# Expert turn epilogue: ordering of the output sums and of the two scatter-adds between ScalarE, VectorE and the Pool queue

A Trainium2 kernel in raw Bass, reviewed for correctness before it was run.

## The reference

~~~python
import jax, jax.numpy as jnp
from jax import lax
import numpy as np
D_MODEL = 1024
BATCH = 1
SEQ = 256
DEPTH = 2
DEC_BATCH = 8
DEC_SEQ = 8
PAST_LEN = 2048
PAGE_SIZE = 128
N_MEM = 256
D_A = 512
K_A = 31
D_B = 1024
K_B = 4
H_B = 8
BW_B = D_B // H_B
LRU_C = 8.0
D_C = 512
H_C = 4
DH_C = D_C // H_C
N_BRANCH = 3
D_IN = 2 * D_A + 2 * D_B + D_C + N_BRANCH * D_MODEL
SPLITS = (2 * D_A, 2 * D_A + D_B, 2 * D_A + 2 * D_B, 2 * D_A + 2 * D_B + D_C)
D_FF = 2816
N_EXPERTS = 8
TOP_K = 2
D_FF_E = 2816
N_DENSE = (DEPTH + 1) // 2
N_MOE = DEPTH // 2
ALPHA = (2.0 * DEPTH) ** 0.25
BETA = (8.0 * DEPTH) ** -0.25
LN_EPS = 1e-5
kernel_name = 'hybrid_conv_rglru_memxattn_decoder_step'
def layer_norm(x, g, b):
    xf = x.astype(jnp.float32)
    mu = jnp.mean(xf, axis=-1, keepdims=True)
    var = jnp.mean(jnp.square(xf - mu), axis=-1, keepdims=True)
    y = (xf - mu) * lax.rsqrt(var + LN_EPS) * g.astype(jnp.float32) + b.astype(jnp.float32)
    return y.astype(x.dtype)
def causal_depthwise_conv(x_full, w, b):
    c = x_full.shape[-1]
    y = lax.conv_general_dilated(x_full, w[:, None, :].astype(x_full.dtype), window_strides=(1,),
                                 padding='VALID', dimension_numbers=('NWC', 'WIO', 'NWC'),
                                 feature_group_count=c)
    return y + b
def rg_lru(x, h0, w_a, b_a, w_x, b_x, lam):
    bsz, t, _ = x.shape
    xh = x.reshape(bsz, t, H_B, BW_B)
    r = jax.nn.sigmoid(jnp.einsum('bthi,hij->bthj', xh, w_a).reshape(bsz, t, D_B) + b_a)
    i = jax.nn.sigmoid(jnp.einsum('bthi,hij->bthj', xh, w_x).reshape(bsz, t, D_B) + b_x)
    log_a = -LRU_C * r.astype(jnp.float32) * jax.nn.softplus(-lam.astype(jnp.float32))
    a = jnp.exp(log_a)
    u = jnp.sqrt(-jnp.expm1(2.0 * log_a)) * (i * x).astype(jnp.float32)
    u = u.at[:, 0].add(a[:, 0] * h0.astype(jnp.float32))
    def combine(left, right):
        return (left[0] * right[0], right[0] * left[1] + right[1])
    _, h = lax.associative_scan(combine, (a, u), axis=1)
    return h.astype(x.dtype), h[:, -1].astype(x.dtype)
def token_mixing(x, buf_a, buf_b, h0, mem_k, mem_v,
                 w_in, b_in, w_conv_a, b_conv_a, ln_a_g, ln_a_b, w_a_out,
                 w_conv_b, b_conv_b, w_rg_a, b_rg_a, w_rg_x, b_rg_x, lru_lambda, w_b_out,
                 w_c_out, w_mix_out):
    bsz, t, _ = x.shape
    z = x @ w_in + b_in
    z_a, z_b, z_g, q, z_m = jnp.split(z, SPLITS, axis=-1)
    u = z_a[..., :D_A] * jax.nn.sigmoid(z_a[..., D_A:])
    u_full = jnp.concatenate([buf_a, u], axis=1)
    c_a = causal_depthwise_conv(u_full, w_conv_a, b_conv_a)
    y_a = jax.nn.silu(layer_norm(c_a, ln_a_g, ln_a_b)) @ w_a_out
    xb_full = jnp.concatenate([buf_b, z_b], axis=1)
    c_b = causal_depthwise_conv(xb_full, w_conv_b, b_conv_b)
    h_seq, h_last = rg_lru(c_b, h0, w_rg_a, b_rg_a, w_rg_x, b_rg_x, lru_lambda)
    y_b = (h_seq * jax.nn.gelu(z_g)) @ w_b_out
    qh = q.reshape(bsz, t, H_C, DH_C)
    s = jnp.einsum('bthd,bmhd->bhtm', qh, mem_k, preferred_element_type=jnp.float32) * (DH_C ** -0.5)
    p = jax.nn.softmax(s, axis=-1)
    o = jnp.einsum('bhtm,bmhd->bthd', p.astype(x.dtype), mem_v).reshape(bsz, t, D_C)
    y_c = o @ w_c_out
    g = jax.nn.sigmoid(z_m).reshape(bsz, t, N_BRANCH, D_MODEL)
    merged = g[:, :, 0] * y_a + g[:, :, 1] * y_b + g[:, :, 2] * y_c
    return (merged @ w_mix_out, u_full[:, -(K_A - 1):], xb_full[:, -(K_B - 1):], h_last)
def swiglu(x, w_g, w_u, w_d):
    return (jax.nn.silu(x @ w_g) * (x @ w_u)) @ w_d
def moe_swiglu(x, w_router, b_router, w_gate, w_up, w_down):
    logits = (x @ w_router + b_router).astype(jnp.float32)
    top_v, top_i = lax.top_k(logits, TOP_K)
    probs = jax.nn.softmax(top_v, axis=-1)
    gates = jnp.sum(jax.nn.one_hot(top_i, N_EXPERTS, dtype=jnp.float32) * probs[..., None], axis=-2).astype(x.dtype)
    out = jnp.zeros_like(x)
    for e in range(N_EXPERTS):
        out = out + gates[..., e:e + 1] * swiglu(x, w_gate[e], w_up[e], w_down[e])
    return out
def setup_inputs(seed: int = 0) -> dict:
    key = jax.random.key(seed)
    ks = jax.random.split(key, 40)
    def nrm(k, shape, scale):
        return jax.random.normal(k, shape, jnp.float32) * scale
    u = jax.random.uniform(ks[20], (DEPTH, D_B), jnp.float32, minval=0.9, maxval=0.999)
    s = u ** (1.0 / LRU_C)
    lru_lambda = jnp.log(s) - jnp.log1p(-s)
    return {
        'x_prompt': nrm(ks[0], (BATCH, SEQ, D_MODEL), 1.0),
        'x_sample': nrm(ks[1], (DEC_BATCH, DEC_SEQ, D_MODEL), 1.0),
        'state_conv_a': nrm(ks[2], (DEPTH, DEC_BATCH, K_A - 1, D_A), 0.5),
        'state_conv_b': nrm(ks[3], (DEPTH, DEC_BATCH, K_B - 1, D_B), 1.0),
        'state_rglru': nrm(ks[4], (DEPTH, DEC_BATCH, D_B), 0.5),
        'cache_mem_k': nrm(ks[5], (DEPTH, DEC_BATCH, N_MEM, H_C, DH_C), 1.0),
        'cache_mem_v': nrm(ks[6], (DEPTH, DEC_BATCH, N_MEM, H_C, DH_C), 1.0),
        'mem_prompt': nrm(ks[7], (BATCH, N_MEM, D_MODEL), 1.0),
        'w_in': nrm(ks[8], (DEPTH, D_MODEL, D_IN), D_MODEL ** -0.5),
        'b_in': nrm(ks[9], (DEPTH, D_IN), 0.02),
        'w_conv_a': nrm(ks[10], (DEPTH, K_A, D_A), K_A ** -0.5),
        'b_conv_a': nrm(ks[11], (DEPTH, D_A), 0.02),
        'ln_a_g': 1.0 + nrm(ks[12], (DEPTH, D_A), 0.02),
        'ln_a_b': nrm(ks[13], (DEPTH, D_A), 0.02),
        'w_a_out': nrm(ks[14], (DEPTH, D_A, D_MODEL), D_A ** -0.5),
        'w_conv_b': nrm(ks[15], (DEPTH, K_B, D_B), K_B ** -0.5),
        'b_conv_b': nrm(ks[16], (DEPTH, D_B), 0.02),
        'w_rg_a': nrm(ks[17], (DEPTH, H_B, BW_B, BW_B), BW_B ** -0.5),
        'b_rg_a': nrm(ks[18], (DEPTH, D_B), 0.02),
        'w_rg_x': nrm(ks[19], (DEPTH, H_B, BW_B, BW_B), BW_B ** -0.5),
        'b_rg_x': nrm(ks[21], (DEPTH, D_B), 0.02),
        'lru_lambda': lru_lambda,
        'w_b_out': nrm(ks[22], (DEPTH, D_B, D_MODEL), D_B ** -0.5),
        'w_mem_kv': nrm(ks[23], (DEPTH, D_MODEL, 2 * D_C), D_MODEL ** -0.5),
        'w_c_out': nrm(ks[24], (DEPTH, D_C, D_MODEL), D_C ** -0.5),
        'w_mix_out': nrm(ks[25], (DEPTH, D_MODEL, D_MODEL), BETA * D_MODEL ** -0.5),
        'ln1_g': 1.0 + nrm(ks[26], (DEPTH, D_MODEL), 0.02),
        'ln1_b': nrm(ks[27], (DEPTH, D_MODEL), 0.02),
        'w_ff_gate': nrm(ks[28], (N_DENSE, D_MODEL, D_FF), D_MODEL ** -0.5),
        'w_ff_up': nrm(ks[29], (N_DENSE, D_MODEL, D_FF), D_MODEL ** -0.5),
        'w_ff_down': nrm(ks[30], (N_DENSE, D_FF, D_MODEL), BETA * D_FF ** -0.5),
        'w_router': nrm(ks[31], (N_MOE, D_MODEL, N_EXPERTS), D_MODEL ** -0.5),
        'b_router': nrm(ks[32], (N_MOE, N_EXPERTS), 0.01),
        'w_e_gate': nrm(ks[33], (N_MOE, N_EXPERTS, D_MODEL, D_FF_E), D_MODEL ** -0.5),
        'w_e_up': nrm(ks[34], (N_MOE, N_EXPERTS, D_MODEL, D_FF_E), D_MODEL ** -0.5),
        'w_e_down': nrm(ks[35], (N_MOE, N_EXPERTS, D_FF_E, D_MODEL), BETA * D_FF_E ** -0.5),
        'ln2_g': 1.0 + nrm(ks[36], (DEPTH, D_MODEL), 0.02),
        'ln2_b': nrm(ks[37], (DEPTH, D_MODEL), 0.02),
    }
def reference(x_prompt, x_sample, state_conv_a, state_conv_b, state_rglru, cache_mem_k, cache_mem_v,
              mem_prompt, w_in, b_in, w_conv_a, b_conv_a, ln_a_g, ln_a_b, w_a_out,
              w_conv_b, b_conv_b, w_rg_a, b_rg_a, w_rg_x, b_rg_x, lru_lambda, w_b_out,
              w_mem_kv, w_c_out, w_mix_out, ln1_g, ln1_b, w_ff_gate, w_ff_up, w_ff_down,
              w_router, b_router, w_e_gate, w_e_up, w_e_down, ln2_g, ln2_b):
    def run_layer(l, x, buf_a, buf_b, h0, mem_k, mem_v):
        mix, nb_a, nb_b, h_last = token_mixing(
            x, buf_a, buf_b, h0, mem_k, mem_v,
            w_in[l], b_in[l], w_conv_a[l], b_conv_a[l], ln_a_g[l], ln_a_b[l], w_a_out[l],
            w_conv_b[l], b_conv_b[l], w_rg_a[l], b_rg_a[l], w_rg_x[l], b_rg_x[l], lru_lambda[l], w_b_out[l],
            w_c_out[l], w_mix_out[l])
        x = layer_norm(ALPHA * x + mix, ln1_g[l], ln1_b[l])
        j = l // 2
        if l % 2 == 0:
            f = swiglu(x, w_ff_gate[j], w_ff_up[j], w_ff_down[j])
        else:
            f = moe_swiglu(x, w_router[j], b_router[j], w_e_gate[j], w_e_up[j], w_e_down[j])
        x = layer_norm(ALPHA * x + f, ln2_g[l], ln2_b[l])
        return x, nb_a, nb_b, h_last
    b_p = x_prompt.shape[0]
    n_mem = mem_prompt.shape[1]
    y_p = x_prompt
    y_s = x_sample
    p_conv_a, p_conv_b, p_h, p_mk, p_mv = [], [], [], [], []
    s_conv_a, s_conv_b, s_h = [], [], []
    for l in range(DEPTH):
        kv = mem_prompt @ w_mem_kv[l]
        mk = kv[..., :D_C].reshape(b_p, n_mem, H_C, DH_C)
        mv = kv[..., D_C:].reshape(b_p, n_mem, H_C, DH_C)
        zero_a = jnp.zeros((b_p, K_A - 1, D_A), x_prompt.dtype)
        zero_b = jnp.zeros((b_p, K_B - 1, D_B), x_prompt.dtype)
        zero_h = jnp.zeros((b_p, D_B), x_prompt.dtype)
        y_p, na, nb, nh = run_layer(l, y_p, zero_a, zero_b, zero_h, mk, mv)
        p_conv_a.append(na)
        p_conv_b.append(nb)
        p_h.append(nh)
        p_mk.append(mk)
        p_mv.append(mv)
        y_s, na, nb, nh = run_layer(l, y_s, state_conv_a[l], state_conv_b[l], state_rglru[l],
                                    cache_mem_k[l], cache_mem_v[l])
        s_conv_a.append(na)
        s_conv_b.append(nb)
        s_h.append(nh)
    return (y_p, y_s, jnp.stack(p_conv_a), jnp.stack(p_conv_b), jnp.stack(p_h), jnp.stack(p_mk), jnp.stack(p_mv),
            jnp.stack(s_conv_a), jnp.stack(s_conv_b), jnp.stack(s_h))
_drawn_inputs = setup_inputs
def setup_inputs(seed=0):
    import zlib
    import numpy as np
    out = dict(_drawn_inputs(seed))
    spreads = {}
    factors = {'b_conv_a': 3.523,
     'ln_a_g': 7.351,
     'ln_a_b': 5.709,
     'b_rg_a': 8.0,
     'b_rg_x': 7.439,
     'b_router': 6.237,
     'cache_mem_k': 3.426,
     'cache_mem_v': 2.96}
    for name, (base, spread) in spreads.items():
        noise = np.random.default_rng([zlib.crc32(name.encode()), seed]).standard_normal(out[name].shape)
        drawn = base * np.exp(spread * noise) if base else spread * noise
        out[name] = __import__('jax').numpy.asarray(drawn.astype(out[name].dtype))
    for name, factor in factors.items():
        out[name] = (out[name] * factor).astype(out[name].dtype)
    return out
~~~

## The kernel before

This version passed the check below.

Parts that the change does not touch are left out, as marked.

~~~python
from contextlib import ExitStack
import concourse.bass as bass
from concourse import mybir
F32 = mybir.dt.float32
F32R = mybir.dt.float32r
I32 = mybir.dt.int32
U32 = mybir.dt.uint32
ALU = mybir.AluOpType
ACT = mybir.ActivationFunctionType
AX = mybir.AxisListType
P = 128
DEPTH = 2
D = 1024
KT = D // P
SEQ, DEC, DSEQ = 256, 8, 8
NSAMP = DEC * DSEQ
T = SEQ + NSAMP
TOK = [0, 128, T - 128]
DUP = 64
N_MEM = 256
D_A, K_A = 512, 31
D_B, K_B = 1024, 4
D_C, H_C = 512, 4
JA, JB, JC = D_A // P, D_B // P, D_C // P
D_IN = 2 * D_A + 2 * D_B + D_C + 3 * D
D_FF = 2816
FT = D_FF // P
NE = 8
CAP = T // 2
CAP_B = CAP - P
NO_ROW = 4096
ALPHA = (2.0 * DEPTH) ** 0.25
EPS = 1e-5
QSCALE = float(P) ** -0.5
LN_STEPS = len(TOK)
HIST = 1 + JB + 2 + JA
SLOTS = 6
E_SLOTS = 11
SPLITS = 3
AHEAD = 2
UNIT = 1024
SBUF_FIRST, SBUF_END = 16512, 229344
BANKS = 8
TURN = (2, 0, 1)
MEAN_AFTER = 2
TAIL, HEAD = T, T + NSAMP
LAST = 3
SCORES = [0, 1, 2, 3, 8, 4, 5, 6, 7, 9]
BRANCHES = [(2, "yc"), (0, "ya"), (1, "yb")]
SEG_A = K_A - 1 + DSEQ
SEG_B = K_B - 1 + DSEQ
LEN_A = K_A - 1 + SEQ + DEC * SEG_A
LEN_B = K_B - 1 + SEQ + DEC * SEG_B
_c = 0
COL = {}
# ... lines 56 to 60 left out
NCOL = _c
PAIR = 2 * UNIT
CHUNKS = [[2 * j, 2 * j + 1] for j in range(5)] + [[FT // 2 - 1]]
NJ = len(CHUNKS)
POSITIONS = []
# ... lines 66 to 69 left out
NPOS = len(POSITIONS)
HI_A, HI_B, LO_B, LO_A = slice(0, P), slice(P, CAP), slice(CAP, CAP + CAP_B), slice(CAP + CAP_B, 2 * CAP)
BOTH_B, HI = slice(P, CAP + CAP_B), slice(0, CAP)
AT = {_key: _n for _n, _key in enumerate(POSITIONS)}
MID = 3 * len(CHUNKS[0])
SLOT_OF = [1, 2, 3, 4] + (NJ - 2) * [0, 1, 2, 3, 4, 5] + [1, 2, 3, 0, 5]
RING_ROW = {_s: _n for _n, _s in enumerate(dict.fromkeys(SLOT_OF))}
E_RING = 6
SPLIT_AHEAD, LOAD_AHEAD = 5, 10
BANK_G, BANK_U, BANK_T, BANK_X, BANK_D, BANK_DB = 0, 1, 2, 3, 4, 6
XT_TILES = [(BANK_G, 0, 3), (BANK_X, 3, 3), (BANK_U, 6, 2)]
# ... lines 81 to 92 left out
ZA_U, ZA_G, ZB, ZG, ZQ, ZM = 0, JA, 2 * JA, 2 * JA + JB, 2 * JA + 2 * JB, 2 * JA + 2 * JB + JC
# ... lines 94 to 96 left out
class Plan:
# ... lines 98 to 111 left out
    def step(self, closes=(), unit=None, split=False):
        self.steps += 1
        for key in closes:
            if key not in self.tiles:
                self.tile(*key)
# ... lines 117 to 122 left out
    def rows(self, l, name, n_units):
        for n in range(6):
            self.tile(l, name, n)
# ... lines 126 to 136 left out
def make_plan():
    p = Plan()
    for l in range(DEPTH):
# ... lines 140 to 147 left out
        for m in range(2):
            p.tile(l, "v", m)
# ... lines 150 to 152 left out
        for n in range(2):
            p.tile(l, "ss", n, bank=turns_of[n])
        for b in range(DEC):
            p.tile(l, "zb", b, bank=turns_of[2 + 2 * (b % 3)])
            p.tile(l, "ps", b, bank=turns_of[3 + 2 * (b % 3)])
# ... lines 158 to 165 left out
        for h in range(H_C):
            p.tile(l, "o", h)
        others = [(p.next_bank + n) % BANKS for n in range(4)]
        p.tile(l, "mean", 0, bank=others[0])
        for n in range(KT):
            p.tile(l, "g", 2, n, bank=others[(n + 1) % 4])
        p.tile(l, "var", 0, bank=others[(KT + 1) % 4])
# ... lines 173 to 206 left out
def trunk(nc, x0, x0T, chan, rows, hist, stream, router_w, router_b, experts,
# ... lines 208 to 211 left out
    with ExitStack() as ctx:
# ... lines 213 to 223 left out
        def sem(name):
            return ctx.enter_context(nc.semaphore(name))
        psum = ctx.enter_context(nc.psum_tensor("psum", [P, BANKS, 512], F32))
# ... lines 227 to 259 left out
        x_rows = nc.dram_tensor("x_rows", [T, D], F32, kind="Internal").ap()
        out_acc = nc.dram_tensor("out_acc", [T, D], F32, kind="Internal").ap()
        ARENA = 28248
# ... lines 263 to 331 left out
        ys_a = arena[:, off[0] - 1024:off[0]]
        gate_b = cut(512)
        sg_b = cut(512)
        ys_b = arena[:, off[0] - 1024:off[0]]
        h_b = cut(512)
        rows_a = cut(D)
        off[0] = 2 * E_RING * PAIR
        wr = cut(KT * NE, KT)
        brow = cut(NE)
        lgT = cut(T)
        lg = cut(3 * NE, 3)
        top = cut(3 * 8, 3)
        topf = cut(3 * 2, 3)
        gate2 = cut(3 * 2, 3)
        den = cut(3)
        m1 = cut(3 * NE, 3)
        m2 = cut(3 * NE, 3)
        hit = cut(3 * NE, 3)
        count = cut(NE)
        nmax = cut(2)
        rows_b = lnp[:, 0, :]
        zero = place("zero", [P, 512], lnp_at + 4 * (D + 3 * CAP), F32R)
        pick = lnp[:, 1, 0:3 * CAP].rearrange("p (t c) -> p t c", t=3)
        xe = place("xe", [P, KT, 2 * CAP], xth_at, F32R)
        hT = place("hT", [P, 2, 4, 2 * CAP], xtl_at, F32R)
        xT = place("xT", [P, KT, T], xtl_at)
        e_ring = place("e_ring", [P, E_RING, 2, UNIT], ring_at)
        eps_c = sb("eps_c", [P, 1])
        stats = sb("stats", [P, 3, 2, 6])
        mv = sb("mv", [P, 3, 4])
        lamw = sb("lamw", [P, 6, DEPTH, JB])
        topi = sb("topi", [P, 3, 8], U32)
        slot_full = [sem(f"slot_full{s}") for s in range(SLOTS)]
        e_full = [sem(f"e_full{s}") for s in range(E_RING)]
        hi_e, lo_e, mm_e = sem("hi_e"), sem("lo_e"), sem("mm_e")
        sig_done, gated_done, hid_done = sem("sig_done"), sem("gated_done"), sem("hid_done")
        ht_done, hth_done, htl_done = sem("ht_done"), sem("hth_done"), sem("htl_done")
        xt_done, xeh_done, xel_done = sem("xt_done"), sem("xeh_done"), sem("xel_done")
        idx_mm, idx_done, rows_landed = sem("idx_mm"), sem("idx_done"), sem("rows_landed")
        out_moved, ys_done, turn_done, scur_done = (sem("out_moved"), sem("ys_done"), sem("turn_done"),
                                                    sem("scur_done"))
        acc_back = [sem(f"acc_back{t}") for t in range(3)]
        x_scaled, acc_in, gate_cur, ys_sum = sem("x_scaled"), sem("acc_in"), sem("gate_cur"), sem("ys_sum")
        hb_ready, hb_sum = sem("hb_ready"), sem("hb_sum")
        fetch_begun, scatter_begun = sem("fetch_begun"), sem("scatter_begun")
        xc_ready = sem("xc_ready")
        mm_done = sem("mm_done")
        evac = [sem(f"evac{b}") for b in range(BANKS)]
        x_in, par_in = sem("x_in"), sem("par_in")
        xt_in = [sem("xt_in0"), sem("xt_in1")]
        memh_ready, meml_ready = sem("memh_ready"), sem("meml_ready")
        xtl_ready, xn_ready = sem("xtl_ready"), sem("xn_ready")
        oh_ready = sem("oh_ready")
        sah_ready, sal_ready = sem("sah_ready"), sem("sal_ready")
        hgh_ready, hgl_ready = sem("hgh_ready"), sem("hgl_ready")
        lo_moved = sem("lo_moved")
        mgh_ready, mgl_ready = sem("mgh_ready"), sem("mgl_ready")
        ln_in = sem("ln_in")
        hi_done, lo_done = sem("hi_done"), sem("lo_done")
        xth_ready = sem("xth_ready")
        dhh_ready, dhl_ready = sem("dhh_ready"), sem("dhl_ready")
        hist_in, hist_small_in = sem("hist_in"), sem("hist_small_in")
        router_in = sem("router_in")
        kv_out, tail_a_out, tail_b_out, h_out, y_out = (sem("kv_out"), sem("tail_a_out"), sem("tail_b_out"),
                                                        sem("h_out"), sem("y_out"))
        const_step, const_ready = sem("const_step"), sem("const_ready")
        hist_ready = sem("hist_ready")
        tails_ready = sem("tails_ready")
        htail_ready = sem("htail_ready")
        dve_step = sem("dve_step")
        dve_placed, act_placed = sem("dve_placed"), sem("act_placed")
        spl_exp, spl_ready = sem("spl_exp"), sem("spl_ready")
        spl_ask = sem("spl_ask")
        eps_ready, bn_done, sa_lin, mg_part = sem("eps_ready"), sem("bn_done"), sem("sa_lin"), sem("mg_part")
        lg_zero, pos_read = sem("lg_zero"), sem("pos_read")
        glu_done = sem("glu_done")
        conv_b_done = sem("conv_b_done")
        conv_a_tap = sem("conv_a_tap")
        negmax = sem("negmax")
        probs = sem("probs")
        dev_ready = sem("dev_ready")
        lna_norm, lna_sig, lna_done = sem("lna_norm"), sem("lna_sig"), sem("lna_done")
        a_ready, tanh_done = sem("a_ready"), sem("tanh_done")
        a2_ready, root_ready = sem("a2_ready"), sem("root_ready")
        h_ready, hg_ready = sem("h_ready"), sem("hg_ready")
        xg_ready = sem("xg_ready")
        nmr_ready = sem("nmr_ready")
        var_ready, std_ready, x_ready = sem("var_ready"), sem("std_ready"), sem("x_ready")
        top_ready, exp_ready = sem("top_ready"), sem("exp_ready")
# ... lines 421 to 450 left out
        def make_hi(act, u):
            q = plan.split[u]
            slot_wait(act, u)
            if q >= SPLITS:
                act.wait_ge(mm_done, split_steps[q - SPLITS])
            act.copy(wh[:, q % SPLITS, :], ring[:, u % SLOTS, :]).then_inc(hi_done, 1)
        def make_lo(dve, u):
            q = plan.split[u]
# ... lines 459 to 481 left out
        def expert_hi(act, m, i=0):
            e_landed(act, m, i)
            if before_in_slot(m) >= 0 or m >= SPLIT_AHEAD:
                act.wait_ge(mm_e, i * NPOS + max(before_in_slot(m) + 1, 1))
            act.copy(wph[:, SLOT_OF[m % NPOS], :], ring_place(m).rearrange("p u c -> p (u c)")).then_inc(hi_e, 1)
        def expert_lo(dve, m, i=0):
            dve.wait_ge(hi_e, i * NPOS + (m + 1))
# ... lines 489 to 503 left out
        def layer_norm_std(act, n, l=None, name=None, ahead=None):
            act.wait_ge(eps_ready, 1)
            act.activation(turn_top[0:1], ones[0:1, 0:1], ACT.Sqrt)
            if name:
                for c in range(2):
                    filled(act, l, name, 4 + c)
                    act.copy(lo_rows[DUP:P, 512 * c:512 * c + 512], bank(l, name, 4 + c)[0:DUP])\
                       .then_inc(lo_moved, 1)
            for m, t in enumerate(TURN):
# ... lines 513 to 523 left out
        def _(sp):
# ... lines 525 to 553 left out
            def free_after(i):
                for m in range(NPOS, NPOS + SPLIT_AHEAD):
                    sp.wait_ge(lo_e, i * NPOS + before_in_slot(m) + 1)
                    sp.sem_inc(e_full[SLOT_OF[m % NPOS]], 16)
            with sp.Fori(0, NE - 1) as i:
                expert(i, i, LOAD_AHEAD + NPOS)
# ... lines 560 to 582 left out
        def _(pool):
# ... lines 584 to 631 left out
                    emptied(pool, l, "zb", j)
                if l:
                    pool.wait_ge(tail_b_out, 16 * l)
                    pool.wait_ge(h_out, 16 * l)
                for j in range(JB):
                    pool.tensor_copy(tail_b[:, j, 0, :], zb[:, j, SEQ:SEQ + K_B - 1]).then_inc(tails_ready, 1)
                    pool.tensor_copy(tail_b[:, j, 1:9, :], seg_b(j, DSEQ, K_B - 1)).then_inc(tails_ready, 1)
                pool.wait_ge(tails_ready, 2 * (JA + JB) * (l + 1))
                pool.dma_start(o_b[l], tails[:, 0:216]).then_inc(tail_b_out, 16)
                pool.wait_ge(h_ready, 4 * (l + 1))
                pool.tensor_copy(tail_h[:, :, 0:1], cb[:, :, SEQ - 1:SEQ]).then_inc(htail_ready, 1)
                pool.tensor_copy(tail_h[:, :, 1:9], cb[:, :, SEQ + DSEQ - 1:T:DSEQ]).then_inc(htail_ready, 1)
                pool.wait_ge(htail_ready, 2 * (l + 1))
                pool.dma_start(o_h[l], tails[:, 216:288]).then_inc(h_out, 16)
                if l == DEPTH - 1:
                    pool.wait_ge(xn_ready, LN_STEPS * (2 * l + 1))
                    pool.dma_start(wr[:], router_w).then_inc(router_in, 16)
                    pool.dma_start(brow, router_b.partition_broadcast(P)).then_inc(router_in, 16)
                pool.wait_ge(x_ready, LN_STEPS * (2 * l + 1))
                if l < DEPTH - 1:
                    pool.dma_start(lnp[:], rows[l, 2:4].partition_broadcast(P)).then_inc(ln_in, 16)
            for t, r in ((0, 0), (1, 0), (2, DUP)):
                pool.dma_start(x_rows[TOK[t] + r:TOK[t] + P], x[r:P, t, :]).then_inc(out_moved, 16)
            pool.wait_ge(out_moved, 48)
            pool.wait_ge(xt_done, 3)
            for t in range(3):
                pool.tensor_scalar(x[:, t, :], x[:, t, :], ALPHA, None, ALU.mult).then_inc(x_scaled, 1)
            pool.wait_ge(x_scaled, 3)
            for t, r in ((0, 0), (1, 0), (2, DUP)):
                pool.dma_start(out_acc[TOK[t] + r:TOK[t] + P], x[r:P, t, :]).then_inc(acc_in, 16)
            def fetch(i):
                pool.wait_ge(idx_done, i + 1)
                pool.sem_inc(fetch_begun, 1)
                pool.indirect_dma_start(rows_a, None, x_rows, bass.IndirectOffsetOnAxis(ap=rows_in[:, 0:1], axis=0),
                                        bounds_check=T - 1, oob_is_err=False).then_inc(rows_landed, 16)
                pool.indirect_dma_start(rows_b[0:CAP_B], None, x_rows,
                                        bass.IndirectOffsetOnAxis(ap=rows_in[0:CAP_B, 1:2], axis=0),
                                        bounds_check=T - 1, oob_is_err=False).then_inc(rows_landed, 16)
            pool.wait_ge(acc_in, 48)
            pool.wait_ge(nv_ready, 1)
            nv = pool.value_load(nvi[0:1, 0:1], min_val=NE, max_val=2 * NE)
            with pool.Fori(0, nv) as i:
                fetch(i + 1)
                pool.wait_ge(ys_done, i * 2 + 2)
                pool.wait_ge(turn_done, i + 1)
                pool.wait_ge(scur_done, i + 1)
                pool.wait_ge(out_moved, i * 32 + 48)
                pool.sem_inc(scatter_begun, 1)
                pool.indirect_dma_start(out_acc, bass.IndirectOffsetOnAxis(ap=rows_out[:, 0:1], axis=0), ys_a, None,
                                        bounds_check=T - 1, oob_is_err=False, compute_op=ALU.add)\
                    .then_inc(out_moved, 16)
                pool.indirect_dma_start(out_acc, bass.IndirectOffsetOnAxis(ap=rows_out[0:CAP_B, 1:2], axis=0),
                                        ys_b[0:CAP_B], None,
                                        bounds_check=T - 1, oob_is_err=False, compute_op=ALU.add)\
                    .then_inc(out_moved, 16)
            pool.wait_ge(xt_done, nv * 3 + 3)
            pool.sem_inc(fetch_begun, 1)
            pool.dma_start(lnp[:], rows[DEPTH - 1, 2:4].partition_broadcast(P)).then_inc(ln_in, 16)
            pool.wait_ge(h_out, 16 * DEPTH)
            pool.wait_ge(kv_out, 32 * DEPTH)
            pool.wait_ge(tail_a_out, 16 * DEPTH)
            pool.wait_ge(tail_b_out, 16 * DEPTH)
        @block.scalar
        def _(act):
            def ident_bias(out, in_, bias):
                return act.activation(out, in_, ACT.Identity, bias=bias)
            queue = list(plan.split)
            def split_for(step):
                while queue and near(queue[0], step):
                    make_hi(act, queue.pop(0))
            for _ in range(10):
                act.sem_inc(act_placed, 1)
            make_hi(act, queue.pop(0))
            for k in range(KT):
                act.wait_ge(xt_in[k // 4], 16)
                act.copy(xTh[:, k], cb[:, k]).then_inc(xth_ready, 1)
                if k == 3:
                    make_hi(act, queue.pop(0))
            make_hi(act, queue.pop(0))
            split_for(tile_of(0, "za", 0).done)
            act.wait_ge(spl_ask, 1)
            act.activation(lamw[:, 1], lamw[:, 0], ACT.Exp).then_inc(spl_exp, 1)
            def scaled(out, l, name, ln, k):
                return act.activation(out, bank(l, name, k)[:, 0:T], ACT.Identity, scale=col(l, ln + "_g", k),
                                      bias=col(l, ln + "_b", k))
            def one_ahead():
                if queue:
                    make_hi(act, queue.pop(0))
            def turned_hi(l, name, ln, first):
                for k in range(KT):
                    if k % 2 == 0:
                        filled(act, l, name, k)
                        if k >= 3:
                            act.wait_ge(xtl_ready, first + k - 2)
                        frees(act.activation(xaff[:, k % 3], bank(l, name, k)[:, 0:T], ACT.Identity,
                                             scale=col(l, ln + "_g", k), bias=col(l, ln + "_b", k)), l, name, k)
                    emptied(act, l, name, k)
                    act.copy(xTh[:, k], xaff[:, k % 3]).then_inc(xth_ready, 1)
                    if k == 3:
                        split_for(tile_of(l, name, 0).done)
# ... lines 732 to 734 left out
            def hidden_hi(f):
                act.copy(hidden[:, f, HEAD:2 * T], dh[:, f % 2, 0:SEQ]).then_inc(dhh_ready, 1)
                act.copy(hidden[:, f, TAIL:HEAD], dh[:, f % 2, SEQ:T]).then_inc(dhh_ready, 1)
            for l in range(DEPTH):
                for n in range(JA):
                    if n == 3:
                        for m, u in enumerate(mem_units[2 * l:2 * l + 2]):
                            slot_wait(act, u)
                            act.copy(memh[:, 4 * m:4 * m + 4].rearrange("p a b -> p (a b)"), ring[:, u % SLOTS, :])\
                                .then_inc(memh_ready, 1)
                    made(l, "za", 2 * n + 1)
# ... lines 746 to 754 left out
                for n in range(H_C):
                    made(l, "k", n)
                    frees(act.copy(kT[:, n], bank(l, "k", n)[:, 0:N_MEM]), l, "k", n)
                for n in range(2):
                    made(l, "v", n)
                    frees(act.copy(vm[:, n], bank(l, "v", n)), l, "v", n)
                def exponentials(n):
                    key = (l, "ps", n) if n < 8 else (l, "ss", n - 8)
# ... lines 763 to 785 left out
                for n in range(H_C + 1):
                    made(l, "pt", n)
                    frees(act.copy(pT[:, n], bank(l, "pt", n)), l, "pt", n)
                def gates_of(br, n, before):
                    made(l, "g", br, n)
# ... lines 791 to 798 left out
                for n in range(H_C):
                    made(l, "o", n)
                    act.copy(oTh[:, n], bank(l, "o", n)[:, 0:T]).then_inc(oh_ready, 1)
                made(l, "var", 0)
                frees(act.activation(dev, bank(l, "var", 0)[:, 0:T], ACT.Sqrt, scale=1.0 / D_A,
# ... lines 804 to 810 left out
                for n in range(JA):
                    act.wait_ge(lna_done, JA * l + n + 1)
                    act.copy(sah[:, n], sa[:, n]).then_inc(sah_ready, 1)
                split_for(tile_of(l, "yc", KT - 1).done)
                act.wait_ge(spl_ready, 1)
# ... lines 816 to 843 left out
                for n in range(KT):
                    gates_of(1, n, "ya")
                    act.wait_ge(hg_ready, JB * l + n + 1)
                    act.copy(hgh[:, n], gg[:, n]).then_inc(hgh_ready, 1)
                for n in range(KT):
                    split_for(tile_of(l, "yb", n).done)
                    act.wait_ge(mg_ready, KT * l + n + 1)
                    act.copy(merged[:, n, HEAD:2 * T], mg[:, n, 0:SEQ]).then_inc(mgh_ready, 1)
                    act.copy(merged[:, n, TAIL:HEAD], mg[:, n, SEQ:T]).then_inc(mgh_ready, 1)
                split_for(last_rows(l, "mix", KT))
                layer_norm_std(act, 2 * l, l, "mix", one_ahead)
                if l % 2 == 0:
                    turned_hi(l, "xt", "ln1", KT)
                    for f in range(FT):
                        split_for(tile_of(l, "g", f).done)
                        filled(act, l, "g", f)
                        if f >= 2:
                            emptied(act, l, "g", f - 2)
                        act.activation(dsig[:, f % 2], bank(l, "g", f)[:, 0:T], ACT.Sigmoid).then_inc(dsig_ready, 1)
                        if f:
                            split_for(tile_of(l, "u", f - 1).done)
                            emptied(act, l, "u", f - 1)
                            hidden_hi(f - 1)
                    split_for(tile_of(l, "u", FT - 1).done)
                    emptied(act, l, "u", FT - 1)
                    hidden_hi(FT - 1)
                    split_for(last_rows(l, "down", FT))
                    layer_norm_std(act, 2 * l + 1, l, "down", one_ahead)
                    turned_hi(l, "xt2", "ln2", 2 * KT)
                else:
                    for k in range(KT):
                        filled(act, l, "xt", k)
                        frees(scaled(xT[:, k], l, "xt", "ln1", k), l, "xt", k)
            expert_hi(act, 0)
            filled(act, "router")
            frees(act.copy(lgT[0:NE], bank("router")[0:NE, 0:T]), "router")
            expert_hi(act, 1)
            act.wait_ge(top_ready, 1)
            act.activation(gate2[:, :, 1], gate2[:, :, 0], ACT.Exp).then_inc(exp_ready, 1)
            def rows_hi(i, n):
                b, k, nk = XT_TILES[n]
                act.wait_ge(xt_done, i * 3 + (n + 1))
                act.copy(xe[:, k:k + nk, HI], psum[:, b, 0:nk * CAP].rearrange("p (k c) -> p k c", k=nk))\
                   .then_inc(xeh_done, 1)
            for n in range(3):
                rows_hi(0, n)
            for m in range(2, SPLIT_AHEAD):
                expert_hi(act, m)
            def turn(i, big):
                act.activation(turn_top[0:1], ones[0:1, 0:1], ACT.Sigmoid)
                if not big:
                    act.sem_inc(hb_ready, NJ)
                def gate_chunk(j):
                    w = 2 * P * len(CHUNKS[j])
                    used(act, "gate", CHUNKS[j][-1], i)
                    if big and j == 0:
                        act.wait_ge(out_moved, i * 32 + 48)
                    if big:
                        act.copy(gate_b[0:CAP_B, 0:w], psum[CAP_B:2 * CAP_B, BANK_X, 0:w])
                    act.activation((sg_e if big else h_b)[:, 0:w], psum[:, BANK_G, 0:w], ACT.Sigmoid)\
                       .then_inc(sig_done, 1)
                def up_chunk(j):
                    w = 2 * P * len(CHUNKS[j])
                    act.wait_ge(gated_done, i * NJ + (j + 1))
                    act.activation(sg_b[0:CAP_B, 0:w], gate_b[0:CAP_B, 0:w], ACT.Sigmoid)
                    used(act, "up", CHUNKS[j][-1], i)
                    act.copy(h_b[0:CAP_B, 0:w], psum[CAP_B:2 * CAP_B, BANK_T, 0:w]).then_inc(hb_ready, 1)
                def hidden_hi(j):
                    nf = 2 * len(CHUNKS[j])
                    act.wait_ge(ht_done, i * NJ + (j + 1))
                    if big:
                        act.copy(hT[:, j // (NJ - 1), 0:nf, HI_B],
                                 psum[:, BANK_U, 0:nf * CAP_B].rearrange("p (f c) -> p f c", f=nf))
                    act.copy(hT[:, j // (NJ - 1), 0:nf, HI_A],
                             psum[:, BANK_T, 0:nf * P].rearrange("p (f c) -> p f c", f=nf)).then_inc(hth_done, 1)
                for n, (kind, f) in enumerate(POSITIONS):
                    j = f // 2
                    begins, ends = f == CHUNKS[j][0], f == CHUNKS[j][-1]
                    if kind == "gate" and begins and j == NJ - 1:
                        hidden_hi(j - 1)
                    if kind == "gate" and (begins if j == 0 else ends):
                        gate_chunk(j)
                    if big and kind == "up" and ends:
                        up_chunk(j)
                    expert_hi(act, n + SPLIT_AHEAD, i)
                    if kind == "gate" and begins and 0 < j < NJ - 1:
                        hidden_hi(j - 1)
                    if n == AT["down", CHUNKS[NJ - 2][0]]:
                        rows_hi(i + 1, 0)
                        hidden_hi(NJ - 1)
                    if n == AT["down", CHUNKS[NJ - 2][-1]]:
                        rows_hi(i + 1, 1)
                        rows_hi(i + 1, 2)
                act.wait_ge(gate_cur, i + 1)
                used(act, "down", FT // 2 - 1, i)
                if big:
                    for c in range(2):
                        act.copy(ys_b[0:CAP_B, 512 * c:512 * c + 512], psum[CAP_B:2 * CAP_B, BANK_DB + c, :])
                for c in range(2):
                    act.activation(ys_a[:, 512 * c:512 * c + 512], psum[:, BANK_D + c, :], ACT.Copy,
                                   scale=gate_out[:, 0:1]).then_inc(ys_done, 1)
            turns(act, turn)
            layer_norm_std(act, 2 * DEPTH - 1)
        @block.vector
        def _(dve):
            for _ in range(24):
                dve.sem_inc(dve_placed, 1)
            steps = [0]
            def link(ins):
                steps[0] += 1
                ins.then_inc(dve_step, 1)
                dve.wait_ge(dve_step, steps[0])
            def mac(out, in0, scalar, in1):
                return dve.scalar_tensor_tensor(out=out, in0=in0, scalar=scalar, in1=in1, op0=ALU.mult, op1=ALU.add)
            def over(v, n):
                return v.unsqueeze(1).to_broadcast([P, n, v.shape[-1]])
            def spread(n, v, t):
                for c in range(2):
                    dve.bn_stats(stats[:, t, c], v[:, t, 512 * c:512 * c + 512]).then_inc(bn_done, 1)
                dve.wait_ge(bn_done, 6 * n + 2 * TURN.index(t) + 2)
                dve.bn_aggr(mv[:, t, 0:2], stats[:, t]).then_inc(var_ready, 1)
            def norm_terms(n, m):
                t = TURN[m]
                dve.wait_ge(std_ready, 3 * n + m + 1)
                link(dve.reciprocal(mv[:, t, 2:3], mv[:, t, 2:3]))
                dve.tensor_scalar(mv[:, t, 3:4], mv[:, t, 0:1], mv[:, t, 2:3], -1.0, ALU.mult, ALU.mult)\
                   .then_inc(nmr_ready, 1)
            def gain_bias(n, v, ahead=()):
                dve.wait_ge(xn_ready, 3 * (n + 1))
                dve.wait_ge(ln_in, 16 * (n + 1))
                for t in range(4):
                    if t < len(ahead):
                        split_at(*ahead[t])
                    if t < 3:
                        dve.tensor_tensor(v[:, t, :], v[:, t, :], lnp[:, 0, :], ALU.mult).then_inc(xg_ready, 1)
                    if t:
                        dve.wait_ge(xg_ready, 3 * n + t)
                        dve.tensor_tensor(v[:, t - 1, :], v[:, t - 1, :], lnp[:, 1, :], ALU.add)\
                           .then_inc(x_ready, 1)
                dve.wait_ge(x_ready, 3 * (n + 1))
            def turned_lo(l, name, ln, first):
                def low(k):
# ... lines 986 to 1284 left out
            dve.memset(gate_next[:], 0.0)
            dve.memset(ys_b, 0.0)
            dve.memset(zero[:].bitcast(F32), 0.0)
            dve.memset(rows_in[:], 0)
# ... lines 1289 to 1371 left out
            def turn(i, big):
# ... lines 1373 to 1393 left out
                        dve.wait_ge(hb_sum, i * NJ + (j + 1))
                        dve.tensor_tensor(h_b[0:CAP_B, 0:w], h_b[0:CAP_B, 0:w], gate_b[0:CAP_B, 0:w], ALU.mult)\
                           .then_inc(hid_done, 1)
                    else:
                        dve.tensor_tensor(h_e[:, 0:w], psum[:, BANK_U, 0:w], h_b[:, 0:w], ALU.mult)\
                           .then_inc(hid_done, 1)
                def hidden_lo(j):
                    nf = 2 * len(CHUNKS[j])
                    dve.wait_ge(hth_done, i * NJ + (j + 1))
                    if big:
                        dve.tensor_tensor(hT[:, j // (NJ - 1), 0:nf, LO_B],
                                          psum[:, BANK_U, 0:nf * CAP_B].rearrange("p (f c) -> p f c", f=nf),
                                          hT[:, j // (NJ - 1), 0:nf, HI_B].bitcast(F32), ALU.subtract)
                    dve.tensor_tensor(hT[:, j // (NJ - 1), 0:nf, LO_A],
                                      psum[:, BANK_T, 0:nf * P].rearrange("p (f c) -> p f c", f=nf),
                                      hT[:, j // (NJ - 1), 0:nf, HI_A].bitcast(F32), ALU.subtract).then_inc(htl_done, 1)
                for n, (kind, f) in enumerate(POSITIONS):
                    j = f // 2
                    begins, ends = f == CHUNKS[j][0], f == CHUNKS[j][-1]
                    if n == AT["gate", 2]:
                        dve.tensor_copy(gate_out[:], gate_next[:]).then_inc(gate_cur, 1)
                        dve.tensor_copy(rows_out[:], rows_next[:]).then_inc(scur_done, 1)
                        dve.wait_ge(gate_cur, i + 1)
                        dve.wait_ge(scur_done, i + 1)
                        rows_chosen(i + 1, psum[:, BANK_X, 0:6])
                    if kind == "gate" and begins and j == NJ - 1:
                        hidden_lo(j - 1)
                    if kind == "gate" and (begins if j == 0 else ends):
                        gate_chunk(j)
                    if kind == "up" and ends:
                        up_chunk(j)
                    expert_lo(dve, n + SPLIT_AHEAD, i)
                    if n == 0:
                        dve.wait_ge(idx_done, i + 1)
                        choose(i + 1)
                    if kind == "gate" and begins and 0 < j < NJ - 1:
                        hidden_lo(j - 1)
                    if n == AT["down", CHUNKS[NJ - 2][0]]:
                        rows_lo(i + 1, 0)
                        hidden_lo(NJ - 1)
                    if n == AT["down", CHUNKS[NJ - 2][-1]]:
                        rows_lo(i + 1, 1)
                        rows_lo(i + 1, 2)
                if big:
                    dve.wait_ge(ys_done, i * 2 + 2)
                    for c in range(2):
                        dve.tensor_tensor(ys_b[0:CAP_B, 512 * c:512 * c + 512], psum[0:CAP_B, BANK_DB + c, :],
                                          ys_b[0:CAP_B, 512 * c:512 * c + 512], ALU.add).then_inc(ys_sum, 1)
                    dve.wait_ge(ys_sum, i * 2 + 2)
                    dve.tensor_scalar(ys_b[0:CAP_B], ys_b[0:CAP_B], gate_out[0:CAP_B, 1:2], None, ALU.mult)
                else:
                    dve.sem_inc(hb_sum, NJ)
                    dve.sem_inc(ys_sum, 2)
                dve.memset(turn_end[:], 0.0).then_inc(turn_done, 1)
            turns(dve, turn)
            n = 2 * DEPTH - 1
            dve.wait_ge(ln_in, 16 * (n + 1))
            for t in TURN:
                dve.wait_ge(acc_back[t], 16)
                spread(n, x, t)
            for m, t in enumerate(TURN):
                dve.wait_ge(var_ready, 3 * n + m + 1)
                dve.scalar_tensor_tensor(out=x[:, t, :], in0=x[:, t, :], scalar=mv[:, t, 0:1], in1=lnp[:, 0, :],
                                         op0=ALU.subtract, op1=ALU.mult).then_inc(xc_ready, 1)
                dve.wait_ge(std_ready, 3 * n + m + 1)
                link(dve.reciprocal(mv[:, t, 2:3], mv[:, t, 2:3]))
                dve.wait_ge(xc_ready, m + 1)
                mac(x[:, t, :], x[:, t, :], mv[:, t, 2:3], lnp[:, 1, :]).then_inc(x_ready, 1)
        @block.tensor
        def _(pe):
            def product(out, lhs, rhs, k, n, **kw):
                return pe.matmul(out, lhs, rhs, start=(k == 0), stop=(k == n - 1), **kw)
            def step(ins):
                ins.then_inc(mm_done, 1)
            def blocks(key, hi, lo, width, kt=KT, unit=None, turned=None):
                h, low = (v.rearrange("p (k n) -> p k n", n=P) for v in (unit or parts(pe, *key)))
                take(pe, *key)
                for k in range(kt):
                    if turned is not None:
                        pe.wait_ge(xtl_ready, turned + k + 1)
                    out = bank(*key)[:, 0:width]
                    pe.matmul(out, h[:, k], hi[:, k], start=(k == 0), stop=False)
                    pe.matmul(out, h[:, k], lo[:, k], start=False, stop=False)
                    ins = pe.matmul(out, low[:, k], hi[:, k], start=False, stop=(k == kt - 1))
                step(ins)
            def rows_of(l, name, nk, both, made):
                def unit(k, t):
                    h, low = parts(pe, l, name, k)
                    r0 = TOK[t]
                    for c in range(2):
                        out, cs = bank(l, name, 2 * t + c), slice(512 * c, 512 * c + 512)
# ... lines 1485 to 1683 left out
            def turn(i, big):
# ... lines 1685 to 1718 left out
                def clear_down():
                    for c in range(2):
                        pe.matmul(psum[:, BANK_D + c, :], zero[:, 0:P], zero[:], start=True, stop=False,
                                  skip_group_check=True)
                        if big:
                            pe.matmul(psum[0:2 * CAP_B, BANK_DB + c, :], zero[:, 0:2 * CAP_B], zero[:], start=True,
                                      stop=False, skip_group_check=True)
                def down(f, at, hidden):
                    h, low = split_of("down", f, 1, at)
                    for u in range(2):
                        th = hidden[:, 2 * (f % 2) + u]
                        final = f == FT // 2 - 1 and u == 1
                        for c in range(2):
# ... lines 1732 to 1734 left out
                            if big:
                                ins = packed(BANK_DB + c, slice(0, 512), th[:, BOTH_B], th[:, HI_B], h[:, u, cs],
                                             low[:, u, cs], False, final)
                    ins.then_inc(mm_e, 1)
# ... lines 1739 to 1826 left out
def kernel(**inputs):
# ... lines 1828 to 1850 left out
    args = [nc.dram_tensor(n, v.shape, F32, kind="ExternalInput").ap() for n, v in arrays.items()]
    args += [nc.dram_tensor(n, s, F32, kind="ExternalOutput").ap() for n, s in outs.items()]
# ... lines 1853 to 1863 left out
~~~

## The change

The change shortens the tail of each expert turn. The scatter-add of the 128 main rows starts as soon as ScalarE has scaled `ys_a`, and only the scatter of the 32 extra rows waits for `turn_done`. In big turns a new semaphore, `yb_moved`, lets VectorE sum each half of `ys_b` right after ScalarE copies that half out of PSUM, instead of after all of `ys_a`. Small turns advance `yb_moved` by 2 so that the per-turn counts stay aligned.

~~~diff
--- before.py
+++ after.py
@@ -372,8 +372,9 @@
                                                     sem("scur_done"))
         acc_back = [sem(f"acc_back{t}") for t in range(3)]
         x_scaled, acc_in, gate_cur, ys_sum = sem("x_scaled"), sem("acc_in"), sem("gate_cur"), sem("ys_sum")
         hb_ready, hb_sum = sem("hb_ready"), sem("hb_sum")
+        yb_moved = sem("yb_moved")
         fetch_begun, scatter_begun = sem("fetch_begun"), sem("scatter_begun")
         xc_ready = sem("xc_ready")
         mm_done = sem("mm_done")
         evac = [sem(f"evac{b}") for b in range(BANKS)]
@@ -672,15 +673,15 @@
             nv = pool.value_load(nvi[0:1, 0:1], min_val=NE, max_val=2 * NE)
             with pool.Fori(0, nv) as i:
                 fetch(i + 1)
                 pool.wait_ge(ys_done, i * 2 + 2)
-                pool.wait_ge(turn_done, i + 1)
                 pool.wait_ge(scur_done, i + 1)
                 pool.wait_ge(out_moved, i * 32 + 48)
                 pool.sem_inc(scatter_begun, 1)
                 pool.indirect_dma_start(out_acc, bass.IndirectOffsetOnAxis(ap=rows_out[:, 0:1], axis=0), ys_a, None,
                                         bounds_check=T - 1, oob_is_err=False, compute_op=ALU.add)\
                     .then_inc(out_moved, 16)
+                pool.wait_ge(turn_done, i + 1)
                 pool.indirect_dma_start(out_acc, bass.IndirectOffsetOnAxis(ap=rows_out[0:CAP_B, 1:2], axis=0),
                                         ys_b[0:CAP_B], None,
                                         bounds_check=T - 1, oob_is_err=False, compute_op=ALU.add)\
                     .then_inc(out_moved, 16)
@@ -892,8 +893,9 @@
             def turn(i, big):
                 act.activation(turn_top[0:1], ones[0:1, 0:1], ACT.Sigmoid)
                 if not big:
                     act.sem_inc(hb_ready, NJ)
+                    act.sem_inc(yb_moved, 2)
                 def gate_chunk(j):
                     w = 2 * P * len(CHUNKS[j])
                     used(act, "gate", CHUNKS[j][-1], i)
                     if big and j == 0:
@@ -937,9 +939,10 @@
                 act.wait_ge(gate_cur, i + 1)
                 used(act, "down", FT // 2 - 1, i)
                 if big:
                     for c in range(2):
-                        act.copy(ys_b[0:CAP_B, 512 * c:512 * c + 512], psum[CAP_B:2 * CAP_B, BANK_DB + c, :])
+                        act.copy(ys_b[0:CAP_B, 512 * c:512 * c + 512], psum[CAP_B:2 * CAP_B, BANK_DB + c, :])\
+                           .then_inc(yb_moved, 1)
                 for c in range(2):
                     act.activation(ys_a[:, 512 * c:512 * c + 512], psum[:, BANK_D + c, :], ACT.Copy,
                                    scale=gate_out[:, 0:1]).then_inc(ys_done, 1)
             turns(act, turn)
@@ -1434,10 +1437,10 @@
                     if n == AT["down", CHUNKS[NJ - 2][-1]]:
                         rows_lo(i + 1, 1)
                         rows_lo(i + 1, 2)
                 if big:
-                    dve.wait_ge(ys_done, i * 2 + 2)
                     for c in range(2):
+                        dve.wait_ge(yb_moved, i * 2 + (c + 1))
                         dve.tensor_tensor(ys_b[0:CAP_B, 512 * c:512 * c + 512], psum[0:CAP_B, BANK_DB + c, :],
                                           ys_b[0:CAP_B, 512 * c:512 * c + 512], ALU.add).then_inc(ys_sum, 1)
                     dve.wait_ge(ys_sum, i * 2 + 2)
                     dve.tensor_scalar(ys_b[0:CAP_B], ys_b[0:CAP_B], gate_out[0:CAP_B, 1:2], None, ALU.mult)
~~~

## The check

The check is the build for the chip, then a run in the instruction-level simulator with its race detector on. The run must end, and the outputs must be finite and agree with the reference within bounds. The ways it can end:

A. it passes
B. a data race: two accesses to the same memory (SBUF, PSUM or DRAM) that nothing orders, a PSUM bank conflict among them
C. a semaphore race: a wait that different increments can meet, or an increment or clear that is not ordered with a wait and can change what the wait sees
D. deadlock or hang: instructions wait on each other for ever, whether the build finds the cycle, the simulator stops, or the run times out
E. NaN or inf turns up in an output or on the way
F. wrong values: finite, but they differ from the reference by more than the check allows
G. a read of memory that was never written or still holds another tile's data, or an access out of bounds
H. the build refuses the kernel: no space, an operand or instruction that the hardware rules do not allow, or a check of the builder such as low-precision accumulation
I. the chip stops the program with an error

## The review, before the run

Constants: T = 320, CAP = 160, CAP_B = 32. The down banks are 4 and 5 (`BANK_D`) and 6 and 7 (`BANK_DB`).

**First scatter moved ahead of `turn_done`.**
- It reads `ys_a` and `rows_out[:, 0:1]`. `ys_done >= i*2+2` covers both ScalarE writes, and `scur_done >= i+1` covers the index copy.
- `out_moved >= i*32+48` still covers the previous pair of scatters.
- In SBUF, VectorE's tail touches only `ys_b`, `gate_out` as a read, and `turn_end`. Safe.

**Second scatter.** It reads `ys_b` after `turn_done`. The `turn_end` memset signals that, behind the `ys_b` scaling on the same in-order engine. Safe.

**`out_moved` counts.** It gains 32 per turn, and every visible wait is a full multiple. No visible wait stops at the half reached between the two scatters. Reuse of `ys_b` as `gate_b` and `sg_b` still waits for `i * 32 + 48` in `gate_chunk(0)`.

**Deadlock.** Pool keeps the same set of waits, one of them later. ScalarE's `ys_b` copies depend on nothing new. No cycle is visible.

**PSUM.**
- VectorE reads bank 6, partitions 0–31, while ScalarE reads bank 7, partitions 32–63. After that ScalarE is on banks 4 and 5.
- The bank and quadrant pairs stay separate. Safe.

**Loss of VectorE's `ys_done` wait.**
- `gate_out` is rewritten at `AT["gate", 2]` of the next turn, after `gate_chunk(0)`. That chunk should wait for the next turn's `sig_done`, which ScalarE raises after its reads of `gate_out` for `ys_a`.
- Small turns already lived without this wait. PE's reuse of banks 4 and 5 therefore cannot have relied on it, although PE's own waits are not shown.

**`yb_moved` values.** Both kinds of turn add 2, so the totals agree: big turn i waits for 2i+1 and 2i+2. Totals do not settle which increment meets the wait, and this is the place that deserves least trust.

- In big turn i the increments ride on the two ScalarE copies and land when those copies complete.
- In a small turn i+1 the code runs `act.sem_inc(yb_moved, 2)` near the top. The Trainium skill's PSUM page says that sequencer-only semaphore operations wait for earlier instructions to be dispatched, not to complete.
- From the copies of turn i to that `sem_inc`, the visible ScalarE code is two `ys_a` activations, the turn boundary, the `turn_top` activation and `act.sem_inc(hb_ready, NJ)`. There is no `wait_ge`.
- That makes five engine instructions, and the skill's TensorE page gives ScalarE a queue of eight. The sequencer can therefore reach the `sem_inc` while the first copy is still running. A 512-column PSUM copy takes roughly half a microsecond.
- `yb_moved` then goes from 2i to 2i+2 with neither half moved. Both VectorE waits pass, and VectorE reads `ys_b` while ScalarE writes it.
- Even when timing is kind, the wait for 2i+1 can be met by two different increments, and nothing orders the `sem_inc` after VectorE's wait.

The sibling `act.sem_inc(hb_ready, NJ)` looks alike but is closed. After its last `hb_ready` copy, ScalarE waits for `ht_done` of the last chunk. That signal follows `hid_done`, which in a big turn follows VectorE's wait on `hb_ready`. `hb_sum` and `ys_sum` are waited on by VectorE itself before its own `sem_inc`. `yb_moved` has no such return path.

Exposure needs a big turn followed by a small one. The body of `turns` is hidden, but compensating increments indexed by a global i make sense only if the two kinds mix. With 640 assignments over 8 experts, not all can exceed 128 rows. If the run has no big turn, has no small turn after a big one, or has a hidden wait in `turns`, the change passes.

**Numerics, shapes, initialisation.** Arithmetic and operands are unchanged, and `ys_b` is zeroed before the loop.

Chances: A 0.34, B 0.10, C 0.47, D 0.03, E 0.01, F 0.03, G 0.01, H 0.01, I 0.00.

Forecast: C

## The result

The version failed with a semaphore race.

~~~text
SemaphoreRace: Activation (I-3708) increments semaphore 140:yb_moved from 2 to 4 and is not ordered after DVE (I-6900)'s wait for it >= 1, which can be met by Activation (I-3701) (incremented it to 1) and also by this update: on hardware the wait may pass after either.
~~~

## The repair

A later version passed the same check. Against the failing version:

~~~diff
--- before.py
+++ after.py
@@ -675,18 +675,19 @@
                 fetch(i + 1)
                 pool.wait_ge(ys_done, i * 2 + 2)
                 pool.wait_ge(scur_done, i + 1)
                 pool.wait_ge(out_moved, i * 32 + 48)
                 pool.sem_inc(scatter_begun, 1)
                 pool.indirect_dma_start(out_acc, bass.IndirectOffsetOnAxis(ap=rows_out[:, 0:1], axis=0), ys_a, None,
                                         bounds_check=T - 1, oob_is_err=False, compute_op=ALU.add)\
                     .then_inc(out_moved, 16)
                 pool.wait_ge(turn_done, i + 1)
+                pool.sem_inc(scatter_begun, 1)
                 pool.indirect_dma_start(out_acc, bass.IndirectOffsetOnAxis(ap=rows_out[0:CAP_B, 1:2], axis=0),
                                         ys_b[0:CAP_B], None,
                                         bounds_check=T - 1, oob_is_err=False, compute_op=ALU.add)\
                     .then_inc(out_moved, 16)
             pool.wait_ge(xt_done, nv * 3 + 3)
             pool.sem_inc(fetch_begun, 1)
             pool.dma_start(lnp[:], rows[DEPTH - 1, 2:4].partition_broadcast(P)).then_inc(ln_in, 16)
             pool.wait_ge(h_out, 16 * DEPTH)
             pool.wait_ge(kv_out, 32 * DEPTH)
@@ -888,19 +889,18 @@
                    .then_inc(xeh_done, 1)
             for n in range(3):
                 rows_hi(0, n)
             for m in range(2, SPLIT_AHEAD):
                 expert_hi(act, m)
             def turn(i, big):
                 act.activation(turn_top[0:1], ones[0:1, 0:1], ACT.Sigmoid)
                 if not big:
                     act.sem_inc(hb_ready, NJ)
-                    act.sem_inc(yb_moved, 2)
                 def gate_chunk(j):
                     w = 2 * P * len(CHUNKS[j])
                     used(act, "gate", CHUNKS[j][-1], i)
                     if big and j == 0:
                         act.wait_ge(out_moved, i * 32 + 48)
                     if big:
                         act.copy(gate_b[0:CAP_B, 0:w], psum[CAP_B:2 * CAP_B, BANK_X, 0:w])
                     act.activation((sg_e if big else h_b)[:, 0:w], psum[:, BANK_G, 0:w], ACT.Sigmoid)\
                        .then_inc(sig_done, 1)
@@ -936,18 +936,20 @@
                     if n == AT["down", CHUNKS[NJ - 2][-1]]:
                         rows_hi(i + 1, 1)
                         rows_hi(i + 1, 2)
                 act.wait_ge(gate_cur, i + 1)
                 used(act, "down", FT // 2 - 1, i)
                 if big:
                     for c in range(2):
                         act.copy(ys_b[0:CAP_B, 512 * c:512 * c + 512], psum[CAP_B:2 * CAP_B, BANK_DB + c, :])\
                            .then_inc(yb_moved, 1)
+                else:
+                    act.sem_inc(yb_moved, 2)
                 for c in range(2):
                     act.activation(ys_a[:, 512 * c:512 * c + 512], psum[:, BANK_D + c, :], ACT.Copy,
                                    scale=gate_out[:, 0:1]).then_inc(ys_done, 1)
             turns(act, turn)
             layer_norm_std(act, 2 * DEPTH - 1)
         @block.vector
         def _(dve):
             for _ in range(24):
                 dve.sem_inc(dve_placed, 1)
@@ -1432,20 +1434,20 @@
                     if kind == "gate" and begins and 0 < j < NJ - 1:
                         hidden_lo(j - 1)
                     if n == AT["down", CHUNKS[NJ - 2][0]]:
                         rows_lo(i + 1, 0)
                         hidden_lo(NJ - 1)
                     if n == AT["down", CHUNKS[NJ - 2][-1]]:
                         rows_lo(i + 1, 1)
                         rows_lo(i + 1, 2)
                 if big:
+                    dve.wait_ge(yb_moved, i * 2 + 2)
                     for c in range(2):
-                        dve.wait_ge(yb_moved, i * 2 + (c + 1))
                         dve.tensor_tensor(ys_b[0:CAP_B, 512 * c:512 * c + 512], psum[0:CAP_B, BANK_DB + c, :],
                                           ys_b[0:CAP_B, 512 * c:512 * c + 512], ALU.add).then_inc(ys_sum, 1)
                     dve.wait_ge(ys_sum, i * 2 + 2)
                     dve.tensor_scalar(ys_b[0:CAP_B], ys_b[0:CAP_B], gate_out[0:CAP_B, 1:2], None, ALU.mult)
                 else:
                     dve.sem_inc(hb_sum, NJ)
                     dve.sem_inc(ys_sum, 2)
                 dve.memset(turn_end[:], 0.0).then_inc(turn_done, 1)
             turns(dve, turn)
~~~

## Which parts matter

Each of these was run through the same check:

- the repair without its part at lines 684 to 684 (from `pool.indirect_dma_start(out_acc, bass.IndirectOffsetOnAxis(ap=rows_out`) of the failing version: passed the check
- the repair without its part at lines 1441 to 1442 (from `for c in range(2):`) of the failing version: passed the check
- only the part of the repair at lines 897 to 897 (from `act.sem_inc(yb_moved, 2)`) of the failing version: deadlocked ("DeadlockException: Deadlock detected! / simulate(): machine quiescent with 9 timeline(s) still parked — deadlock: /   core 0 I-14517: parked on DeviceAcquire { device: Engine { engine: Activation, component: WAIT_STAGE }, role: OTHER, parts: DeviceParts { mask: 65535, mode: 0 } }")
- the repair without its part at lines 945 to 945 (from `for c in range(2):`) of the failing version: deadlocked ("DeadlockException: Deadlock detected! / simulate(): machine quiescent with 12 timeline(s) still parked — deadlock: /   core 0 I-14515: parked on DeviceAcquire { device: Engine { engine: Activation, component: WAIT_STAGE }, role: OTHER, parts: DeviceParts { mask: 65535, mode: 0 } }")
- only the part of the repair at lines 684 to 684 (from `pool.indirect_dma_start(out_acc, bass.IndirectOffsetOnAxis(ap=rows_out`) of the failing version: failed with a semaphore race, as before
- only the part of the repair at lines 945 to 945 (from `for c in range(2):`) of the failing version: failed with a semaphore race, as before

## Why

**The fault.** The line at fault is `act.sem_inc(yb_moved, 2)` near the top of a small turn. It keeps the totals right, but nothing orders it after VectorE's waits on `yb_moved` in the big turn before.

The message can be counted out:
- I-6900 waits for at least 1. VectorE waits for `i * 2 + (c + 1)`, so this is turn 0, c = 0, and turn 0 is big.
- I-3701 raises the count to 1. Only the `ys_b` copies add 1, so it is the first copy of turn 0. The second copy takes the count to 2.
- I-3708 takes it from 2 to 4. Only the small-turn line adds 2, and each turn adds 2 in all, so it belongs to turn 1, which is small.

In ScalarE's code, the two `ys_b` copies of turn 0 are followed by two `ys_a` activations, the boundary in `turns`, the `turn_top` activation, `act.sem_inc(hb_ready, NJ)` and then the increment. No visible line there waits for VectorE. An addition of 2 to a count of 0 meets both VectorE waits, and to a count of 1 the second, without the copies that they stand for. In the simulated run the updates came as 1, 2, 4. The checker objects that nothing orders the addition of 2 after VectorE's wait for 1.

**The cure.** The repair deletes the increment at line 897 and places it in an `else` beside the copies. There it stands after `act.wait_ge(gate_cur, i + 1)`. VectorE raises `gate_cur` at `AT["gate", 2]` of turn i, later in its code than its `yb_moved` waits of turn i - 1. The increment of turn 1 therefore cannot come before VectorE has passed both waits of turn 0. This is a real ordering edge and not a silencing of the check.

Both halves of the move are needed:
- Adding the `else` alone leaves the old increment in place, and the same race is reported.
- Deleting the old increment without the `else` deadlocks, both alone and inside the rest of the repair.

The deadlock messages name no semaphore, but the counts can account for them if a later turn of the run is big. After one or more uncounted small turns, the copies of a big turn i reach at most 2i. VectorE's wait at the end of that turn, for 2i+1 (or 2i+2 in the repair), stands after the position loop. The next possible increments are ScalarE's copies in a later turn, behind that turn's `gate_cur` wait. VectorE raises that count later in its code than the stuck wait. VectorE waits for ScalarE's increments, and ScalarE then waits for VectorE.

**Lines that do not matter here.**
- The merged wait `dve.wait_ge(yb_moved, i * 2 + 2)` can be left out: the repair without it passed. The per-half waits were sound. With them the second copy's increment can also meet the first wait, but only after the first copy, since ScalarE is in order.
- The repair without the added `pool.sem_inc(scatter_begun, 1)` passed the check too, and alone that line leaves the race.

The smallest repair these runs support is the moved increment alone. That combination was not run.

**Not settled.** The body of `turns` is left out, so any drain at the turn boundary cannot be seen. No wait on `scatter_begun` is shown either, so the purpose of that line is open.

## On a chip

It could do harm on a chip. The Trainium skill's PSUM page says that a sequencer-only semaphore operation waits for earlier instructions to be dispatched, not completed, so the increment by 2 could let VectorE read `ys_b` before or while ScalarE's copies fill it, and wrong sums could be scattered into `out_acc`. No run shows such wrong values, and whether the hidden turn boundary drains ScalarE is not shown.

## The review in hindsight

The review was right in letter and in cause. The deciding step was "Totals do not settle which increment meets the wait": after finding that both kinds of turn add 2, it went on to ask what orders the small turn's increment after VectorE's wait. It listed ScalarE's instructions between the copies and the `sem_inc` and found no `wait_ge` among them.

The comparison with `hb_ready` agrees with the runs, none of which reports a race on it. That sibling has the same form, but by the review's account a return path through `ht_done` and `hid_done` closes it (some of the VectorE and PE lines on that path are left out), and the review said that "`yb_moved` has no such return path."

The condition it set, a big turn followed by a small one, is what the message shows: turn 0 big, turn 1 small. It left 0.34 on a pass and named three ways to one: no big turn in the run, no small turn after a big one, or a hidden wait in `turns`. It did not discuss `scatter_begun`, but the runs show that line has no part in this failure.

## What to carry to other kernels

When one branch of a loop skips a signal and adds a compensating increment, equal totals are not enough. Check also what keeps the increment from meeting an earlier wait in place of the signal which that wait stands for. The repair here put it where the other branch signals, behind a wait on the waiter's progress in the same trip; dropping it altogether can starve a later trip and deadlock. Without a wait or a drain before it that covers them, a plain semaphore increment is no sign that earlier engine instructions have completed.
